# A change to a kernel

A Trainium2 kernel in Tile. Each change is traced through the code before it is run; then its result is given, and at the end why.

## The inputs

From the reference program:

~~~python
D_MODEL = 1024
BATCH = 1
SEQ = 256
DEPTH = 1
SSD_INNER = D_MODEL
SSD_HEAD_DIM = 64
SSD_HEADS = SSD_INNER // SSD_HEAD_DIM
SSD_GROUPS = 4
SSD_STATE = 128
SSD_CHUNK = 128
SSD_CONV = 4
SSD_BC = SSD_GROUPS * SSD_STATE
SSD_CONV_CH = SSD_INNER + 2 * SSD_BC
DT_MIN = 0.001
DT_MAX = 0.1
ATT_HEAD_DIM = 64
ATT_HEADS = D_MODEL // 128
ATT_INNER = ATT_HEADS * ATT_HEAD_DIM
Q_BLOCK = 128
N_GROUPS = 4
EXPERTS_PER_GROUP = 4
N_EXPERTS = N_GROUPS * EXPERTS_PER_GROUP
TOP_K = 2
EXPERT_FF = D_MODEL // 2
IN_SIZES = (SSD_INNER, SSD_CONV_CH, SSD_HEADS, ATT_INNER, ATT_INNER, ATT_INNER, ATT_HEADS, D_MODEL, D_MODEL)
N_IN = sum(IN_SIZES)
N_MOD = 6
DEEPNORM_ALPHA = (2 * DEPTH) ** 0.25
DEEPNORM_BETA = (8 * DEPTH) ** -0.25
LN_EPS = 1e-5
DEPTH_2 = 2
HEAD_DIM = 64
ROPE_THETA = 10000.0
NORM_EPS = 1e-6
QUERY_BLOCK = 128
N_MEM = 256
SWA_HEADS = 8
SWA_KV_HEADS = 2
SWA_WINDOW = 128
NSA_HEADS = 8
NSA_KV_GROUPS = 2
NSA_CMP_BLOCK = 32
NSA_CMP_STRIDE = 16
NSA_SEL_BLOCK = 64
def setup_inputs(seed=0):
    out = dict(first_inputs(seed))
    for name, value in second_inputs(seed + 1).items():
        if name != "x":
            out[name + "_2"] = value
    return out
def setup_inputs(seed=0):
    import zlib
    import numpy as np
    out = dict(_drawn_inputs(seed))
    spreads = {}
    factors = {'b_mod': 3.553,
     'conv_b': 5.441,
     'd_skip': 3.688,
     'ssd_norm_w': 4.55,
     'b_router_group': 6.046,
     'b_router_expert': 8.0,
     'swa_sinks_2': 3.651,
     'nsa_pe_k_2': 8.0,
     'mla_q_norm_2': 3.851,
     'norm_xattn_2': 3.464}
    for name, (base, spread) in spreads.items():
        noise = np.random.default_rng([zlib.crc32(name.encode()), seed]).standard_normal(out[name].shape)
        drawn = base * np.exp(spread * noise) if base else spread * noise
        out[name] = jnp.asarray(drawn.astype(out[name].dtype))
    for name, factor in factors.items():
        out[name] = (out[name] * factor).astype(out[name].dtype)
    return out
~~~

## The kernel

This version passes the check below. Parts that the changes do not touch are left out, as marked.

~~~python
from contextlib import ExitStack, contextmanager
import numpy as np
import concourse.bass as bass
import concourse.tile as tile
from concourse import mybir
F32 = mybir.dt.float32
F32R = mybir.dt.float32r
BF = mybir.dt.bfloat16
I32 = mybir.dt.int32
AF = mybir.ActivationFunctionType
ALU = mybir.AluOpType
AX = mybir.AxisListType
PSUM = bass.MemoryType.PSUM
P = 128
T = 256
D = 1024
NEG = -1e30
ALPHA = 2.0 ** 0.25
LN_EPS = 1e-5
RMS_EPS = 1e-6
FF = 2816
CST = {}
_parts = []
def _add(name, arr):
# ... lines 25 to 27 left out
    _parts.append(arr)
# ... lines 29 to 50 left out
    return u.to_broadcast(shape)
class Build:
    PAGES = {4: 21, 2: 7, 1: 5}
    RAW, HL = 6, 4
    def __init__(self, nc, tc, A, out, dbg=None, stop=None):
# ... lines 56 to 62 stand in the diff
        self.keep = []
    def a(self, kb, name, dt=F32):
        page = self.free[kb].pop(0)
        t = self.pool.tile([P, kb * 256], dt, tag=f"p{kb}_{page}", bufs=1, name=name)
        self.where[id(t)] = (kb, page)
        self.keep.append(t)
        return t
    def f(self, *tiles):
        for t in tiles:
            kb, page = self.where.pop(id(t))
            self.free[kb].append(page)
    def small(self, shape, name, bufs=2):
# ... lines 75 to 79 left out
        elif len(shape) == 4:
            v = v.rearrange("p (a b c) -> p a b c", a=shape[1], b=shape[2])
        return v
    PS = {"lin": 2, "S": 2, "tp": 1, "o": 1, "m": 2}
    def bank(self, tag, name):
        return self.ps.tile([P, 512], F32, tag=tag, bufs=self.PS[tag], name=name)
# ... lines 86 to 88 left out
    def raw(self, src, a, b):
        t = self.wp.tile([P, 2048], F32, tag="raw", bufs=self.RAW, name="raw")
        v = t[:, :a * b]
        self.lastraw = self.nc.sync.dma_start(v.rearrange("p (a b) -> p a b", a=a), src)
        return v
    def wparts(self, rv, b, pages=None):
        if self.behind:
            b0, self.behind = self.behind[0], self.behind[1:]
            with self.after(*b0):
                return self.wparts1(rv, b, pages)
        return self.wparts1(rv, b, pages)
    def wparts1(self, rv, b, pages):
        n = rv.shape[1]
        if pages is not None:
            hi, lo = self.a(4, "pwh", F32R), self.a(4, "pwl", F32R)
            pages += [hi, lo]
            hi, lo = hi[:, :n], lo[:, :n]
            self.nc.scalar.copy(hi, rv)
            self.weng.tensor_sub(lo, rv, hi.bitcast(F32))
# ... lines 108 to 115 stand in the diff
        s = max(1, 1024 // b) * b
        parts = []
        for i in range(0, a * b, s):
            parts += self.wparts(r[:, i:min(i + s, a * b)], b, pages)
        return parts
    def wpages(self, src, a, b):
        r, hi, lo = self.a(4, "pw"), self.a(4, "pwh", F32R), self.a(4, "pwl", F32R)
        self.nc.sync.dma_start(r.rearrange("p (a b) -> p a b", a=a), src)
        self.split(hi, lo, r)
        self.f(r)
        return [(hi[:, j:j + b], lo[:, j:j + b]) for j in range(0, 1024, b)], (hi, lo)
    def mm3(self, out, l, r, start, stop):
        m = self.nc.tensor.matmul
# ... lines 129 to 141 stand in the diff
        if inturn:
            todo.sort(key=lambda j: j[:2])
        for t, k, w in todo:
            self.mm3(ps[t][:, :n], [v[:, t * P:(t + 1) * P] for v in x(k)], w, k == 0, k == KT - 1)
        return ps
    def linS(self, x, KT, W, n0, b):
        ps = [self.bank("lin", f"psA{t}") for t in range(2)]
        used = []
        if isinstance(b, tuple):
            w = [self.wblk(W[:, o:o + 256].rearrange("(k p) n -> p k n", p=P), KT, 256, pages=used) for o in b]
            parts = lambda k: [(j * 256, w[j][k]) for j in range(2)]
            width = 256
        else:
            w = []
            for k0 in range(0, KT, 4):
                kk = min(4, KT - k0)
                w += self.wblk(W[k0 * P:(k0 + kk) * P, n0:n0 + b].rearrange("(k p) n -> p k n", p=P), kk, b, pages=used)
            parts = lambda k: [(0, w[k])]
            width = b
        def step(t, ks):
            n = len(parts(0))
            for j in range(n):
                for k in ks:
# ... lines 165 to 168 left out
                    m(out, xs[0], p[0], start=k == 0 and j == 0, stop=False, skip_group_check=n > 1)
                    m(out, xs[0], p[1], start=False, stop=False, skip_group_check=n > 1)
                    m(out, xs[1], p[0], start=False, stop=k == KT - 1, skip_group_check=n > 1)
        return ps, step, used
    def wB(self, KT, W, n0, r=None):
        return self.wblk(W[:, n0:n0 + 256].rearrange("(k p) n -> p k n", p=P), KT, 256, r)
    def linB(self, x, KT, W, n0, r=None, w=None):
        ps = self.bank("lin", "psB").rearrange("p (a b) -> p a b", a=2)
        w = w or self.wB(KT, W, n0, r)
        for f in range(2):
            for k in range(KT):
                self.mm3(ps[:, f, :], [v[:, f * P:(f + 1) * P] for v in w[k]], x(k), k == 0, k == KT - 1)
        return ps
    def split(self, hi, lo, src):
        return self.nc.scalar.copy(hi, src), self.nc.vector.tensor_sub(lo, src, hi.bitcast(F32))
    def newT(self, KT, name):
        n = (KT + 3) // 4
# ... lines 186 to 189 left out
    def T(self, xT):
        return lambda k: [v.rearrange("p (a b) -> p a b", a=4)[:, k % 4, :] for v in xT[k // 4]]
    def featT(self, src, KT, xT, t):
        s = slice(t * P, (t + 1) * P)
        for i in range(0, KT, 4):
            n = min(4, KT - i)
# ... lines 196 to 199 left out
            self.chain.append(self.split(h, l, pt))
    def rsq(self, src, mul, eps, n, name):
        v = self.small([P, n], name + "v")
        self.nc.gpsimd.tensor_scalar(v, src, float(mul), float(eps), op0=ALU.mult, op1=ALU.add)
# ... lines 204 to 212 left out
    def square(self, sq, n, x, out=None):
        c = slice(n * 512, (n + 1) * 512)
        self.nc.scalar.activation(sq[0][:, c] if out is None else out, x[:, c], AF.Square, accum_out=sq[1][:, n:n + 1])
        if n == 0:
            self.nc.gpsimd.tensor_scalar(sq[2], sq[1][:, 0:1], 1.0 / D, RMS_EPS, op0=ALU.mult, op1=ALU.add)
    def newsq(self):
        return [(self.a(4, "xn"), self.small([P, 2], "ssq"), self.small([P, 1], "sse")) for t in range(2)]
    def rms1(self, sq, r):
        nc = self.nc
        v = self.small([P, 1], "rv")
        nc.gpsimd.tensor_scalar(v, sq[1][:, 1:2], 1.0 / D, sq[2], op0=ALU.mult, op1=ALU.add)
# ... lines 224 to 245 left out
        self.f(g)
        return xT
    def lnstat(self, st, n, x):
        self.laststat = self.nc.vector.bn_stats(st[:, n, :], x[:, n * 512:(n + 1) * 512])
    def newst(self):
# ... lines 251 to 257 stand in the diff
        if st is None:
            st = self.small([P, 2, 6], "bst", 4)
            for n in range(2):
# ... lines 261 to 270 stand in the diff
            then(n)
    def bcast(self, kb, src, name, eng=None):
        n = src.shape[0]
        t = self.a(kb, name)
        (eng or self.nc.gpsimd).dma_start(t[:, :n], src.unsqueeze(0).to_broadcast([P, n]))
        return t
    def smax(self, S, nh, nk, nsink=None, gate=None):
# ... lines 278 to 285 left out
        for h in range(nh):
            le = nc.scalar.activation(pr[:, h, :], S[:, h, :], AF.Exp, bias=nm[:, h:h + 1], accum_out=den[:, h:h + 1])
# ... lines 288 to 298 left out
    def ptile(self, pr, nh, n, eng):
        nc = self.nc
        tp = self.bank("tp", "tp")[:, :nh * n * P].rearrange("p (a b) -> p a b", a=nh)
        for h in range(nh):
            for k in range(n):
                nc.tensor.transpose(tp[:, h, k * P:(k + 1) * P], pr[:, h, k * P:(k + 1) * P], self.ident)
        page = self.a(2, "PT")
        PT = page[:, :nh * n * P].rearrange("p (a b) -> p a b", a=nh)
        if eng == "s":
            nc.scalar.copy(PT, tp)
        else:
            nc.vector.tensor_copy(PT, tp)
        return page, PT
    def attn(self, qk, V, out, first=True, nsink=None, gate=None, swa=False):
# ... lines 313 to 315 left out
        for i, heads in ((0, (0, 1, 2, 3)), (1, (0, 1)), (1, (2, 3))):
            nk = (i + 1) * P
            nh = len(heads)
            S = self.bank("S", "S")[:, :nh * nk].rearrange("p (a b) -> p a b", a=nh)
            qk(S, heads, i, nk)
            if swa and i == 1:
                nc.tensor.matmul(S[:, :, 0:P], self.identb, self.smaskb.rearrange("p (a b) -> p a b", a=2), start=False, stop=False,
                                 skip_group_check=True)
            nc.tensor.matmul(S[:, :, i * P:nk], self.identb, mk(self.cmaskb, nh), start=False, stop=True, skip_group_check=True)
# ... lines 325 to 329 left out
        for h in range(4):
            q = o[(h % 2) * 64:(h % 2) * 64 + 64, h // 2, :]
            P0, P1 = PTs[0, 0][1], PTs[1, h // 2 * 2][1]
            nc.tensor.matmul(q[:, 0:P], V(h, 0), P0[:, h, :], start=first and h < 2, stop=True, skip_group_check=True)
            nc.tensor.matmul(q[:, P:T], V(h, 0), P1[:, h % 2, 0:P], start=False, stop=False, skip_group_check=True)
            nc.tensor.matmul(q[:, P:T], V(h, 1), P1[:, h % 2, P:T], start=False, stop=True, skip_group_check=True)
        for page, _ in PTs.values():
            self.f(page)
        return o
    def qkpairs(self, qT, kbd):
        def qk(S, heads, i, nk):
            for n, p in enumerate(sorted({h // 2 for h in heads})):
                self.nc.tensor.matmul(S[:, 2 * n:2 * n + 2, :], qT(p)[:, i * P:(i + 1) * P], kbd(p)[:, :, 0:nk],
                                      start=n == 0, stop=False, skip_group_check=True)
# ... lines 344 to 346 left out
    def osplit(self, oT, g, o):
        h, l = [v.rearrange("p (a b) -> p a b", a=4)[:, 2 * g:2 * g + 2, :] for v in oT[0]]
        self.split(h, l, o)
    def run(self):
        nc, tc, A = self.nc, self.tc, self.A
        with tc.tile_pool(name="cst", bufs=1) as self.cp, tc.tile_pool(name="w", bufs=2) as self.wp, \
                tc.tile_pool(name="sm", bufs=2) as self.sm, tc.tile_pool(name="pages", bufs=1) as self.pool, \
                tc.tile_pool(name="ps", bufs=1, space=PSUM) as self.ps:
            self.setup()
            self.kx, self.vx = {}, {}
            mT = self.memT(0)
            self.keys(0, mT)
            self.freeT(mT)
# ... lines 360 to 378 left out
    def setup(self):
        nc, A, cp = self.nc, self.A, self.cp
# ... lines 381 to 385 left out
        pt = self.bank("m", "ptc0")
# ... lines 387 to 391 left out
        self.modq = cp.tile([P, 2, 8], F32, name="modq")
# ... lines 393 to 398 left out
        nc, A, cp = self.nc, self.A, self.cp
# ... lines 400 to 406 left out
        pt = self.bank("m", "pt0")
# ... lines 408 to 420 left out
        nc, A, cp = self.nc, self.A, self.cp
# ... lines 422 to 454 left out
        self.late = mp, rr, r1, rd, d8
# ... lines 456 to 468 left out
        pt = self.bank("m", "pt1")
# ... lines 470 to 475 left out
    def after(self, *ins):
        with ExitStack() as e:
            for i in ins:
                e.enter_context(self.tc.issue_after(i.ins))
            yield
    def ropetables(self):
        nc, A, cp, C = self.nc, self.A, self.cp, self.C
# ... lines 483 to 503 left out
        nc.scalar.activation(cs, r, AF.Sin, scale=0.5)
# ... lines 505 to 514 left out
    def modps(self, j, n, acc, late=False):
        ps = self.bank("m", "psmod")
# ... lines 517 to 541 left out
    def mod01(self, j, n):
        acc = self.a(4, "macc")
# ... lines 544 to 555 left out
    def modsteps(self, j):
        acc = self.a(4, "macc")
# ... lines 558 to 567 left out
    def modendq(self, ja):
        j, acc = ja
        ps = self.bank("m", "psmod")
# ... lines 571 to 579 left out
    def modend(self, ja):
        j, acc = ja
# ... lines 582 to 584 left out
    def mod_tm(self, j, dst):
        for n in range(2):
            ps = self.bank("m", "pmod")
            for k in range(4):
                kt = n * 4 + k
                self.nc.tensor.matmul(ps[:, k * P:(k + 1) * P], self.modf[:, j, kt:kt + 1].to_broadcast([P, P]), self.ident,
                                      start=True, stop=True, skip_group_check=True)
            self.nc.scalar.copy(dst[:, n * 512:(n + 1) * 512], ps)
    def modtp(self, xn, i, tag="m"):
        pt = self.bank(tag, "ptr").rearrange("p (k n) -> p k n", k=4)
# ... lines 595 to 598 left out
        pt = self.bank("m", "ptr").rearrange("p (k n) -> p k n", k=4)
# ... lines 600 to 602 left out
    def modT(self, pt, hf, i, js, dve=True):
        for k in range(4):
            kt = i * 4 + k
# ... lines 606 to 610 left out
    def mixer1(self):
        nc, A = self.nc, self.A
        W = A["w_in"][0]
        v4 = lambda t: t.rearrange("p (a b) -> p a b", a=4)
        hT = self.newT(8, "hT")
        xn = [self.a(4, f"xn{t}") for t in range(2)]
# ... lines 617 to 625 left out
        def half(i, eng):
            for t in range(2):
                page = self.a(2, "hf")
                hf = v4(page)
                self.modT(pts[t, i], hf, i, 0, i == 1)
                h, l = [v4(v)[:, :, t * P:(t + 1) * P] for v in hT[i]]
                nc.scalar.copy(h, hf)
                eng.tensor_sub(l, hf, h.bitcast(F32))
                self.f(page)
# ... lines 635 to 666 left out
        nc.scalar.activation(e, az, AF.Exp, scale=-1.0)
# ... lines 668 to 724 left out
        ps = self.linA(x, 8, W, 4112, 512)
# ... lines 726 to 779 left out
        for g in range(4):
# ... lines 781 to 790 left out
            for j in range(2):
                ab = self.bank("S", "ab").rearrange("p (r n) -> p r n", r=2)
                for r in range(2):
                    h = g * 4 + 2 * j + r
                    nc.tensor.matmul(ab[:, r, :], self.ident[:16, h:h + 1].to_broadcast([16, P]), cumT, start=r == 0, stop=False,
                                     skip_group_check=True)
                eAp = self.a(1, "eA")
                eA = eAp.rearrange("p (r l) -> p r l", r=2)
                nc.scalar.activation(eA, ab[:, :, P:T], AF.Exp)
                nc.tensor.matmul(ab, self.identb, self.dmaskb, start=False, stop=True, skip_group_check=True)
# ... lines 801 to 806 left out
                nc.vector.tensor_mul(eA, eA, bc(Cf[:, g, P:T], 1, 2))
                for r in range(2):
                    h = g * 4 + 2 * j + r
                    o = y[r * 64:r * 64 + 64, j, :]
                    nc.tensor.matmul(o[:, 0:P], xdt[0][:, h, :], seg[:, r, 0, :], start=True, stop=True, skip_group_check=True)
                    nc.tensor.matmul(o[:, P:T], xdt[1][:, h, :], seg[:, r, 1, :], start=True, stop=False, skip_group_check=True)
                    nc.tensor.matmul(o[:, P:T], prev[:, 2 * j + r, :], eA[:, r, :], start=False, stop=True, skip_group_check=True)
                self.f(eAp, sgp)
                k = g * 2 + j
                nc.vector.scalar_tensor_tensor(G(k), xbc(k), self.dsk[:, k:k + 1], y[:, j, :], op0=ALU.mult, op1=ALU.add)
# ... lines 817 to 819 left out
        for b in range(4):
            ps = self.linB(x, 8, W, b * 256)
            zlast = nc.scalar.activation(v4(zp[b // 2])[:, 2 * (b % 2):2 * (b % 2) + 2, :], ps, AF.Silu)
        sg = [[self.a(4, f"sg{j}{t}") for t in range(2)] for j in range(2)]
        with self.after(zlast):
            self.ropetables()
        steps = self.modsteps(5)
        def step5():
            nonlocal mod5
            with self.after(self.lastraw):
                mod5 = next(steps)
        mod5 = None
        for j in (1, 0):
            for n in range(2):
                ps = self.linA(x, 8, W, 4632 + j * D + n * 512, 512)
                step5()
                for t in range(2):
                    nc.scalar.activation(sg[j][t][:, n * 512:(n + 1) * 512], ps[t], AF.Sigmoid)
# ... lines 838 to 845 left out
        nc.vector.tensor_reduce(gs, v4(sq[0]).rearrange("p k t -> p t k"), axis=AX.X, op=ALU.add)
        gs1 = self.a(1, "gs1")
        nc.vector.tensor_reduce(gs1, v4(sq[1]).rearrange("p k t -> p t k"), axis=AX.X, op=ALU.add)
        pg = self.bank("m", "pg")
        for t in range(2):
            for n, q in enumerate((gs, gs1)):
                nc.tensor.matmul(pg[:, t:t + 1], q[:, t * P:(t + 1) * P], self.ones[:, 0:1], start=n == 0, stop=n == 1)
        gss = self.small([P, 2], "gss", 1)
        nc.vector.tensor_copy(gss, pg[:, 0:2])
        grs = self.rsq(gss, 1.0 / D, LN_EPS, 2, "grs")
        gT = self.newT(8, "gT")
        for j in range(2):
            for k in range(4):
                nc.vector.tensor_scalar(v4(Gp[j])[:, k, :], v4(Gp[j])[:, k, :], self.ssdw[:, 4 * j + k:4 * j + k + 1], None, op0=ALU.mult)
            self.split(gT[j][0], gT[j][1], Gp[j])
        self.f(*xp, gs, gs1)
        for n in range(2):
            c = slice(n * 512, (n + 1) * 512)
            ps = self.linA(self.T(oT), 4, A["w_att_o"][0], n * 512, 512)
            step5()
            for t in range(2):
                nc.vector.tensor_mul(sg[1][t][:, c], sg[1][t][:, c], ps[t])
        self.freeT(oT)
        for n in range(2):
            c = slice(n * 512, (n + 1) * 512)
            ps = self.linA(self.T(gT), 8, A["w_ssd_o"][0], n * 512, 512, inturn=n == 1)
            step5()
            for t in range(2):
                v = sg[0][t][:, c]
                nc.vector.scalar_tensor_tensor(v, ps[t], grs[:, t:t + 1], v, op0=ALU.mult, op1=ALU.mult)
                nc.vector.tensor_add(sg[1][t][:, c], sg[1][t][:, c], v)
        self.freeT(gT)
        mT = self.newT(8, "mT")
        for t in range(2):
            self.featT(sg[1][t], 8, mT, t)
        c = self.chain[-4:]
        self.behind = [(), (), c[1], c[1]] + [c[3]] * 4
        with self.after(*self.chain[-1]):
            self.mT0 = self.memT(0)
        gt = self.a(4, "gt1")
        self.mod_tm(2, gt)
        g = self.bcast(4, A["ln1_g"][0], "l1g")
        b = self.bcast(4, A["ln1_b"][0], "l1b")
        st = self.newst()
        for n in range(2):
            c = slice(n * 512, (n + 1) * 512)
            ps = self.linA(self.T(mT), 8, A["w_o"][0], n * 512, 512, inturn=True)
            for t in range(2):
                nc.vector.tensor_mul(sg[0][t][:, c], ps[t], gt[:, c])
                nc.vector.scalar_tensor_tensor(sg[0][t][:, c], self.x[t][:, c], ALPHA, sg[0][t][:, c], op0=ALU.mult, op1=ALU.add)
# ... lines 896 to 907 stand in the diff
        o = self.small([P, 2, 4], name, 1)
        nc.vector.tensor_tensor(o, x, bc(mx, 2, 4), op=ALU.is_ge)
        nc.vector.tensor_mul(o, o, bc(self.C("prio"), 1, 2))
        m = self.small([P, 2], name + "m", 1)
        nc.vector.tensor_reduce(m, o, axis=AX.X, op=ALU.max)
        nc.vector.tensor_tensor(o, o, bc(m, 2, 4), op=ALU.is_equal)
        return o
    def rmax(self, x, name, op=ALU.max):
# ... lines 916 to 922 stand in the diff
        self.nchunk += 1
        if kind == "r":
            r = self.raw(src, n, b)
            return [r[:, k * b:(k + 1) * b] for k in range(n)]
        out = []
        for h, tag in enumerate(("hi", "lo")):
            m = n // 2
            t = self.wp.tile([P, 1024], F32, tag=tag, bufs=self.HL, name="wx")
            v = t.rearrange("p (a b) -> p a b", a=m)
            self.lastraw = self.nc.sync.dma_start(v, src[:, h * m:(h + 1) * m, :])
            out += [v[:, k, :] for k in range(m)]
        return out
    def moe(self):
        nc, tc, A = self.nc, self.tc, self.A
# ... lines 937 to 941 left out
        hT = [self.a(4, f"h2T{i}") for i in range(2)]
        xh = [self.a(4, f"xnh{t}", F32R) for t in range(2)]
        xl = [self.a(4, f"xnl{t}", F32R) for t in range(2)]
        pl = self.bank("o", "plog")
# ... lines 946 to 952 stand in the diff
                for k in range(4):
                    kt = i * 4 + k
                    o = v4(hT[i])[:, k, ts]
# ... lines 956 to 968 stand in the diff
        nc.vector.tensor_add(lg, pl[:, 0:40].rearrange("p (a b) -> p a b", a=2), bc(self.rb, 1, 2))
        gl = lg[:, :, 0:4]
        gm = self.rmax(gl, "gm")
        oh = self.first(gl, gm, "oh")
# ... lines 973 to 975 left out
        nc.vector.tensor_reduce(ein, pr.rearrange("p t g e -> p t e g"), axis=AX.X, op=ALU.add)
# ... lines 977 to 979 left out
        nc.vector.scalar_tensor_tensor(e2, o1, NEG, ein, op0=ALU.mult, op1=ALU.add)
# ... lines 981 to 988 left out
        for t in range(2):
            nc.tensor.matmul(pk[:, t * 16:t * 16 + 16], self.stri, sf[:, t, :], start=True, stop=t == 0, skip_group_check=True)
        nc.tensor.matmul(pk[:, 16:32], self.ones, sf[:, 0, :], start=False, stop=True, skip_group_check=True)
        rr = self.small([P, 2, 16], "rr", 1)
        nc.vector.scalar_tensor_tensor(rr, pk[:, 0:32].rearrange("p (a b) -> p a b", a=2), 1.0, sf, op0=ALU.add, op1=ALU.mult)
        nc.vector.tensor_scalar(rr, rr, -1.0, None, op0=ALU.add)
# ... lines 995 to 1000 left out
        gp = self.rmax(ex, "gp", ALU.add)
# ... lines 1002 to 1006 left out
        nc.vector.tensor_scalar(w1, d, 1.0, None, op0=ALU.add)
# ... lines 1008 to 1017 left out
        gov = self.small([P, 2, 16], "gov", 1)
        nc.vector.scalar_tensor_tensor(gov, rr, 63.5, g16, op0=ALU.is_ge, op1=ALU.mult)
        ov = self.small([P, 2, 16], "ov", 1)
        nc.vector.tensor_scalar(ov, rr, 63.5, None, op0=ALU.is_ge)
        of = self.small([P, 1], "of", 1)
        nc.vector.tensor_reduce(of, ov.rearrange("p t e -> p (t e)"), axis=AX.X, op=ALU.add)
        pf = self.bank("o", "pof")
        nc.tensor.matmul(pf[:, 0:1], self.ones, of, start=True, stop=True)
        oi = self.cp.tile([1, 1], I32, name="oi")
# ... lines 1027 to 1035 stand in the diff
        def gather(b, k):
            ps = self.bank("o" if k % 2 else "tp", "pga")
            for t in range(2):
                r = Sp[t][:, b * 512:(b + 1) * 512]
                for n, v in enumerate((xh, xl)):
# ... lines 1041 to 1051 stand in the diff
        Sf = [v.bitcast(F32) for v in Sp]
        def slots(q):
            pg = self.bank("m", "pgs")
            pt = v4(self.bank("m", "pst"))
            for j in range(2):
                e = slice(2 * (q + 4 * j), 2 * (q + 4 * j) + 2)
                for t in range(2):
                    sq = Sf[t][:, (q + 4 * j) * P:(q + 4 * j + 1) * P]
                    nc.tensor.matmul(pg[:, 2 * j:2 * j + 2], sq, g16[:, t, e], start=t == 0, stop=t == 1, skip_group_check=True)
                    nc.tensor.transpose(pt[:, 2 * j + t, :], sq, self.ident)
            for i in range(2):
                c = slice(i * 64, (i + 1) * 64)
                nc.vector.tensor_copy(gs[c, :].rearrange("p (j q) -> p q j", j=2)[:, q, :], pg[c, 0:4].rearrange("p (j i) -> p i j", i=2)[:, i, :])
# ... lines 1065 to 1088 stand in the diff
                yh, yl, yp = self.a(2, "yh", F32R), self.a(2, "yl", F32R), self.a(2, "yf")
                nc.vector.tensor_mul(yp, y[n], gt[:, n * 512:(n + 1) * 512])
                self.split(yh, yl, yp)
# ... lines 1092 to 1126 stand in the diff
                for k in range(2):
                    for n in range(2):
                        for i in range(2):
                            nc.tensor.matmul(y[n][i * 64:i * 64 + 64, :], v4(hx)[:, 2 * c + k, i * 64:i * 64 + 64], w[i][k][:, n * 512:(n + 1) * 512],
                                             start=c == 0 and k == 0, stop=c == 1 and k == 1, skip_group_check=True)
            self.f(hid, hx)
            late = y
        with self.after(self.lastraw):
            mT = self.memT(1)
            w = self.wB(8, A["w_xkv_2"][1], 0)
        self.combine(ST[1][:, 3, :], evac(late), acc, st)
        self.f(*xgp[1], *STp)
        with self.after(self.lastraw):
            g = self.bcast(4, A["ln2_g"][0], "l2g", nc.sync)
            b = self.bcast(4, A["ln2_b"][0], "l2b", nc.sync)
        self.keys(1, mT, w)
        def filler():
            self.values(1, mT)
            self.freeT(mT)
        self.filler = filler
        self.sq = self.newsq()
        for t in range(2):
# ... lines 1149 to 1158 stand in the diff
                xn = self.a(4, "xov")
                self.ln(xn, self.x[t])
                for i in range(2):
                    pt = self.modtq(xn, i)
                    for k in range(4):
                        kt = i * 4 + k
                        nc.vector.tensor_scalar(v4(hT[i])[:, k, t * P:(t + 1) * P], pt[:, k, :], self.modq[:, 1, kt:kt + 1], self.modq[:, 0, kt:kt + 1],
                                                op0=ALU.mult, op1=ALU.add)
                self.f(xn)
# ... lines 1168 to 1174 stand in the diff
                        nc.sync.dma_start(wv, A[n][0, e].rearrange("(p k) n -> p k n", k=8)[:, k0:k0 + 2, :])
                        for k in range(k0, k0 + 2):
                            for t in range(2):
                                nc.tensor.matmul(ps[t], v4(hT[k // 4])[:, k % 4, t * P:(t + 1) * P], wv[:, k - k0, :], start=k == 0, stop=k == 7)
                        self.f(w)
                    for t in range(2):
                        if j == 0:
                            nc.scalar.activation(hid[t], ps[t], AF.Silu)
                        else:
                            nc.vector.scalar_tensor_tensor(hid[t], hid[t], gov[:, t, e:e + 1], ps[t], op0=ALU.mult, op1=ALU.mult)
                for t in range(2):
                    pt = v4(self.bank("m", "ptov"))
                    for k in range(4):
                        nc.tensor.transpose(pt[:, k, :], hid[t].rearrange("p (f k) -> p k f", k=4)[:, k, :], self.ident)
# ... lines 1189 to 1195 stand in the diff
                        nc.sync.dma_start(wv, A["w_down"][0, e].rearrange("(p j) n -> p j n", j=4)[:, k0:k0 + 2, c])
                        for k in range(k0, k0 + 2):
                            for t in range(2):
                                nc.tensor.matmul(ps[t], v4(hid[t])[:, k, :], wv[:, k - k0, :], start=k == 0, stop=k == 3)
                        self.f(w)
                    for t in range(2):
                        tmp = self.a(2, "tov")
                        nc.vector.tensor_mul(tmp, ps[t], self.gt2[:, c])
                        nc.vector.tensor_add(acc[t][:, c], acc[t][:, c], tmp)
# ... lines 1205 to 1207 left out
    def combine(self, ST, y, acc, st=None):
        nc = self.nc
        for n in range(2):
            c = slice(n * 512, (n + 1) * 512)
            for t in range(2):
                ps = self.bank("o" if t else "tp", "pco")
                nc.tensor.matmul(ps, ST[:, t * P:(t + 1) * P], y[n][0], start=True, stop=False)
                nc.tensor.matmul(ps, ST[:, t * P:(t + 1) * P], y[n][1], start=False, stop=True)
                nc.vector.tensor_add(acc[t][:, c], acc[t][:, c], ps)
                if st is not None:
                    self.lnstat(st[t], n, acc[t])
        self.f(*y[0], *y[1])
    def glu(self, pg, pu):
        h = self.a(2, "hid")
        hv = h.rearrange("p (a b) -> p a b", a=2)
        self.nc.scalar.activation(hv, pg, AF.Silu)
        self.nc.vector.tensor_mul(hv, hv, pu)
        hl = self.a(4, "hhl", F32R)
        self.split(hl[:, 0:512], hl[:, 512:1024], h)
# ... lines 1227 to 1247 left out
    def tp4(self, src, dst, t, scale=1.0):
        pt = self.bank("m", "tp4").rearrange("p (a b) -> p a b", a=4)
        for k in range(4):
            self.nc.tensor.transpose(pt[:, k, :], src[:, k * P:(k + 1) * P], self.ident)
        self.nc.scalar.activation(dst.rearrange("p (a b) -> p a b", a=4)[:, :, t * P:(t + 1) * P], pt, AF.Copy, scale=scale)
    def kdiag(self, src, dst, t):
        nc = self.nc
        s = slice(t * P, (t + 1) * P)
        pt = self.bank("m", "tpk")[:, :T].rearrange("p (a b) -> p a b", a=2)
# ... lines 1257 to 1259 left out
        nc.scalar.copy(d[0:64, :, 0, s], pt[0:64])
        nc.scalar.copy(d[64:P, :, 1, s], pt[64:P])
# ... lines 1262 to 1272 left out
    def mixer2(self, l):
        nc, A = self.nc, self.A
        W = A["w_in_2"][l]
# ... lines 1276 to 1278 left out
        x = self.T(hT)
# ... lines 1280 to 1284 left out
        self.behind = [(), (), self.chain[1], self.chain[1]] + [self.chain[3]] * 4
        ps = self.linA(x, 8, W, 2072, 384, inturn=True)
# ... lines 1287 to 1293 left out
        ps = self.linA(x, 8, W, 2456, 288, tag="S")
# ... lines 1295 to 1302 left out
        ps = self.linA(x, 8, W, 0, 512)
# ... lines 1304 to 1351 left out
        ps = self.linA(x, 8, W, 512, 256)
# ... lines 1353 to 1366 left out
        ps = self.linA(x, 8, W, 1280, 512)
# ... lines 1368 to 1375 left out
        ps = self.linA(x, 8, W, 768, 512)
# ... lines 1377 to 1385 left out
        ps = self.linA(x, 8, W, 1792, 280)
# ... lines 1387 to 1396 left out
        for g in range(2):
            o = None
            for kD, vv, j in ((ksD, vsp, 1), (kwD, vwp, 2)):
                def out(o=o, g=g):
# ... lines 1401 to 1403 left out
                    for p in range(2):
                        h = g * 4 + 2 * p
                        nc.tensor.matmul(o[:, p, :], vbd[:, h:h + 2, :].rearrange("p a b -> p (a b)"), pcT, start=p == 0, stop=False,
                                         skip_group_check=True)
# ... lines 1408 to 1414 left out
        sg = {}
# ... lines 1416 to 1431 left out
        mT = self.newT(8, "mT")
# ... lines 1433 to 1435 left out
        for j in range(3):
            self.f(*sg[j])
# ... lines 1438 to 1440 left out
        self.behind = [(), (), c[1], c[1]] + [c[3]] * 4
        for n in range(2):
            c = slice(n * 512, (n + 1) * 512)
            ps = self.linA(self.T(mT), 8, A["w_out_2"][l], n * 512, 512, inturn=True)
            for t in range(2):
                nc.vector.scalar_tensor_tensor(self.x[t][:, c], ps[t], 0.5, self.x[t][:, c], op0=ALU.mult, op1=ALU.add)
                self.square(self.sq[t], n, self.x[t])
        self.freeT(mT)
        for t in range(2):
            self.dump(f"xa{l}", self.x[t], t)
    def compress(self, l, kcv, bqT, gat):
        nc, A = self.nc, self.A
# ... lines 1453 to 1479 left out
        nc.scalar.activation(th, cm, AF.Tanh, scale=0.5)
        nc.vector.tensor_scalar(sT, cm, 0.5, None, op0=ALU.mult)
        nc.vector.scalar_tensor_tensor(sT, th, 1.0, sT, op0=ALU.add, op1=ALU.mult)
# ... lines 1483 to 1496 left out
        sc = self.bank("m", "scmp")[:, 0:T].rearrange("p (t h c) -> p t h c", t=2, h=8)
        for t in range(2):
            for p in range(4):
                nc.tensor.matmul(sc[:, t, 2 * p:2 * p + 2, :], bqT.rearrange("p (a b) -> p a b", a=4)[:, p, t * P:(t + 1) * P],
                                 kbd[:, p // 2, :, :], start=True, stop=True, skip_group_check=True)
# ... lines 1502 to 1510 left out
        nc.vector.tensor_reduce(den, E, axis=AX.X, op=ALU.add)
        nc.vector.scalar_tensor_tensor(den, den, 0.0, den, op0=ALU.is_equal, op1=ALU.add)
# ... lines 1513 to 1516 left out
        pt = self.bank("m", "ptc")
        for t in range(2):
            nc.tensor.transpose(pt[:, t * P:(t + 1) * P], E[:, t, :, :].rearrange("p h c -> p (h c)"), self.ident)
        nc.scalar.copy(pcT, pt[:, 0:T])
        self.f(Ep)
        return pcT, vbdp
    def memT(self, l):
# ... lines 1524 to 1526 left out
        if self.memr is None:
            self.memr = []
            for t in range(2):
# ... lines 1530 to 1532 left out
                    self.f(junk)
                self.memr.append(self.rms1(sq[t], self.cp.tile([P, 1], F32, name=f"memr{t}")))
        return self.normT([q[0] for q in sq], self.A["norm_mem_2"][l], "memT", sq, self.nc.scalar if not self.kx else None, self.memr)
    def keys(self, l, mT, w=None):
        self.kx[l] = self.a(4, "kT")
# ... lines 1538 to 1546 stand in the diff
        self.nc.scalar.activation(self.small([P, 1], "prime"), self.ones[:, 0:1], func)
    def xattn(self, l):
        nc, A = self.nc, self.A
        v4 = lambda t: t.rearrange("p (a b) -> p a b", a=4)
# ... lines 1551 to 1553 left out
        self.behind = [self.mend, self.mend, self.chain[1], self.chain[1]]
        ps, step, used = self.linS(self.T(hT), 8, A["w_xq_2"][l], 0, 512)
        oT = self.newT(4, "oxT")
        def query(t):
            q = self.a(2, "xq")
            nc.scalar.copy(q, ps[t])
            self.tp4(q, qT, t, 128.0 ** -0.5)
            self.f(q)
        def probs(t):
            r = []
            for b in range(2):
                S = self.bank("S", "S").rearrange("p (a b) -> p a b", a=2)
                for n in range(2):
                    nc.tensor.matmul(S[:, n, :], v4(qT)[:, 2 * b + n, t * P:(t + 1) * P], v4(kT)[:, 2 * b + n, :], start=True, stop=True)
                r.append(self.smax(S, 2, T))
            return r
        def mix(t, r):
            o = self.bank("o", "oT").rearrange("p (a b) -> p a b", a=4)
            for b, (page, pr) in enumerate(r):
                PT = self.ptile(pr, 2, 2, "s" if b and t else "v")
                self.f(page)
                for n in range(2):
                    h = 2 * b + n
                    for kb in range(2):
                        nc.tensor.matmul(o[:, h, :], vx[:, kb * 512 + h * P:kb * 512 + (h + 1) * P],
                                         PT[1][:, n, kb * P:(kb + 1) * P], start=kb == 0, stop=kb == 1, skip_group_check=True)
                self.f(PT[0])
            h, l = [v.rearrange("p (a b) -> p a b", a=4)[:, :, t * P:(t + 1) * P] for v in oT[0]]
            self.split(h, l, o)
# ... lines 1583 to 1586 left out
        behind = self.chain[3]
# ... lines 1588 to 1594 left out
        self.behind = [behind] * 4
        w = [self.wblk(A["w_xo_2"][l][:, n * 512:(n + 1) * 512].rearrange("(k p) n -> p k n", p=P), 4, 512) for n in range(2)]
        for t in range(2):
            mix(t, (p0, p1)[t])
            for n in range(2):
                c = slice(n * 512, (n + 1) * 512)
                ps = self.bank("lin", f"psA{t}")
                for k in range(4):
                    self.mm3(ps, [v[:, t * P:(t + 1) * P] for v in self.T(oT)(k)], w[n][k], k == 0, k == 3)
# ... lines 1604 to 1609 left out
    def ffn(self, l):
        nc, A = self.nc, self.A
        W = A["w_gate_up_2"][l]
        hT = self.normT(self.x, A["norm_ffn_2"][l], "hT", self.sq)
        x = self.T(hT)
        self.behind = [self.pend, self.pend, self.chain[1], self.chain[1]]
        self.weng = nc.vector
        ps, step, used = self.linS(x, 8, W, 0, (0, FF))
        self.weng = nc.vector
        self.behind = [self.chain[3]] * 4
        hl = self.a(4, "hhl", F32R)
        hid = [hl]
        for t in range(2):
# ... lines 1623 to 1626 left out
            pt = self.bank("m", "pth")[:, 0:T].rearrange("p (a b) -> p a b", a=2)
# ... lines 1628 to 1630 left out
            self.split(hv[:, 0], hv[:, 1], pt)
            self.f(h)
        self.f(*used)
        for b in range(1, 11):
            pg = self.linB(x, 8, W, b * 256)
            pu = self.linB(x, 8, W, FF + b * 256)
            hid.append(self.glu(pg, pu))
        self.freeT(hT)
        acc = [[self.bank("S", f"pd0{n}") for n in range(2)], [self.bank(q, f"pd1{n}") for n, q in enumerate(("tp", "o"))]]
        todo = []
        for b in range(11):
            w = self.wblk(A["w_down_2"][l][b * 256:(b + 1) * 256, :].rearrange("(k p) n -> p k n", p=P), 2, D)
# ... lines 1643 to 1664 left out
    arrays, A = {}, {}
# ... lines 1666 to 1675 left out
~~~

## The check

Each version is built for the chip and then run in the instruction-level simulator with its race detector on. The run must end, and the outputs must be finite and agree with the reference within bounds. A version can fail by a data race, a semaphore race, a deadlock, NaN or inf, wrong values, a read of memory that it has not written, or a refusal by the build. The simulator fills memory that was never written with NaN and refuses most reads of bytes that still belong to an earlier tile. Tile gives a tile its slot at its first write; tiles of one tag take their slots in the order in which the code first writes them, while other ready work may be reordered; a deadlock over slots is found when the kernel is built.

## Change 1, to the kernel above

~~~diff
--- before.py
+++ after.py
@@ -56,7 +56,6 @@
         self.nc, self.tc, self.A, self.out, self.dbg, self.stop = nc, tc, A, out, dbg or {}, stop
         self.wsplits = []
         self.weng = nc.vector
-        self.loeng = []
         self.pre, self.chain, self.behind, self.memr = {}, [], [], None
         self.free = {kb: list(range(n)) for kb, n in self.PAGES.items()}
         self.where = {}
@@ -108,8 +107,7 @@
             return [(hi[:, j:j + b], lo[:, j:j + b]) for j in range(0, n, b)]
         hi = self.wp.tile([P, 1024], F32R, tag="hi", bufs=self.HL, name="whi")[:, :n]
         lo = self.wp.tile([P, 1024], F32R, tag="lo", bufs=self.HL, name="wlo")[:, :n]
-        self.wsplits.append((self.nc.scalar.copy(hi, rv), self.loeng.pop(0).tensor_sub(lo, rv, hi.bitcast(F32)) if self.loeng else
-                             self.nc.vector.tensor_sub(lo, rv, hi.bitcast(F32))))
+        self.wsplits.append(self.split(hi, lo, rv))
         return [(hi[:, j:j + b], lo[:, j:j + b]) for j in range(0, n, b)]
     def wblk(self, src, a, b, r=None, pages=None):
         r = self.raw(src, a, b) if r is None else r
@@ -129,13 +127,13 @@
         m(out, l[0], r[0], start=start, stop=False)
         m(out, l[0], r[1], start=False, stop=False)
         self.lastmm = m(out, l[1], r[0], start=False, stop=stop)
-    def linA(self, x, KT, W, n0, n, r=None, inturn=False, tag="lin"):
+    def linA(self, x, KT, W, n0, n, r=None, inturn=False, tag="lin", ws=None):
         ps = [self.bank(tag, f"psA{t}") for t in range(2)]
         kb = min(KT, 4)
         todo = []
         for k0 in range(0, KT, kb):
             kk = min(kb, KT - k0)
-            w = self.wblk(W[k0 * P:(k0 + kk) * P, n0:n0 + n].rearrange("(k p) n -> p k n", p=P), kk, n, r)
+            w = ws[k0:k0 + kk] if ws else self.wblk(W[k0 * P:(k0 + kk) * P, n0:n0 + n].rearrange("(k p) n -> p k n", p=P), kk, n, r)
             for t in range(2):
                 for k in range(kk):
                     todo.append((t, k0 + k, w[k]))
@@ -251,7 +249,7 @@
         return [self.small([P, 2, 6], "bst", 4) for t in range(2)]
     def lnfin(self, st):
         mv = self.small([P, 2], "bmv", 4)
-        self.nc.vector.bn_aggr(mv, st)
+        self.lastaggr = self.nc.vector.bn_aggr(mv, st)
         return mv, self.rsq(mv[:, 1:2], 1.0, LN_EPS, 1, "rs")
     def ln(self, out, x, st=None):
         nc = self.nc
@@ -261,10 +259,13 @@
                 self.lnstat(st, n, x)
         mv, r = self.lnfin(st)
         nc.vector.tensor_scalar(out, x, mv[:, 0:1], r, op0=ALU.subtract, op1=ALU.mult)
-    def lngb(self, out, v, st, g, b, then):
+    def lngb(self, out, v, st, g, b, then, mid=None):
         nc = self.nc
         mv, r = self.lnfin(st)
-        nc.vector.scalar_tensor_tensor(v, v, mv[:, 0:1], g, op0=ALU.subtract, op1=ALU.mult)
+        i = nc.vector.scalar_tensor_tensor(v, v, mv[:, 0:1], g, op0=ALU.subtract, op1=ALU.mult)
+        if mid:
+            with self.after(i):
+                mid()
         for n in range(2):
             c = slice(n * 512, (n + 1) * 512)
             nc.vector.scalar_tensor_tensor(out[:, c], v[:, c], r, b[:, c], op0=ALU.mult, op1=ALU.add)
@@ -896,12 +897,14 @@
                 self.lnstat(st[t], n, sg[0][t])
         self.freeT(mT)
         self.modend(mod5)
-        self.behind0 = [(), (self.laststat,)]
+        rv = [self.raw(A["w_xkv_2"][0][k * 512:(k + 1) * 512, 512:].rearrange("(k p) n -> p k n", p=P), 4, 512) for k in range(2)]
+        self.wv0 = self.wparts(rv[0][:, :1024], 512)
+        self.v0part = lambda i: self.wv0.extend(self.wparts(rv[i // 2][:, i % 2 * 1024:(i % 2 + 1) * 1024], 512))
         self.st2 = self.newst()
         for t in range(2):
-            self.lngb(self.x[t], sg[0][t], st[t], g, b, lambda n, t=t: self.lnstat(self.st2[t], n, self.x[t]))
+            self.lngb(self.x[t], sg[0][t], st[t], g, b, lambda n, t=t: self.lnstat(self.st2[t], n, self.x[t]),
+                      (lambda: self.v0part(1)) if t else None)
             self.dump("x1", self.x[t], t)
-        self.behind0 += [(self.laststat,)] * 2
         self.f(g, b, gt, *sg[0], *sg[1])
     def first(self, x, mx, name):
         nc = self.nc
@@ -916,7 +919,7 @@
         m = self.small([P, 2], name, 1)
         self.nc.vector.tensor_reduce(m, x, axis=AX.X, op=op)
         return m
-    CHUNKS = "rrhrh"
+    CHUNKS = "rrrrrrhhhh"
     def wchunk(self, src):
         n, b = src.shape[1:]
         kind = self.CHUNKS[self.nchunk % len(self.CHUNKS)]
@@ -946,7 +949,14 @@
         xns = []
         for t in range(2):
             xn = self.a(4, "xn")
-            self.ln(xn, self.x[t], self.st2[t])
+            mv, r = self.lnfin(self.st2[t])
+            if t:
+                with self.after(self.lastaggr):
+                    self.v0part(2)
+            i = nc.vector.tensor_scalar(xn, self.x[t], mv[:, 0:1], r, op0=ALU.subtract, op1=ALU.mult)
+            if t:
+                with self.after(i):
+                    self.v0part(3)
             ts = slice(t * P, (t + 1) * P)
             for i in range(2):
                 pt = self.modtq(xn, i)
@@ -956,13 +966,14 @@
                     if k % 2:
                         nc.vector.tensor_scalar(o, pt[:, k, :], self.modq[:, 1, kt:kt + 1], self.modq[:, 0, kt:kt + 1], op0=ALU.mult, op1=ALU.add)
                     else:
-                        nc.scalar.activation(o, pt[:, k, :], AF.Identity, scale=self.modq[:, 1, kt:kt + 1], bias=self.modq[:, 0, kt:kt + 1])
+                        lastev = nc.scalar.activation(o, pt[:, k, :], AF.Identity, scale=self.modq[:, 1, kt:kt + 1], bias=self.modq[:, 0, kt:kt + 1])
             for k in range(8):
                 nc.tensor.matmul(pl[:, t * 20:t * 20 + 20], v4(hT[k // 4])[:, k % 4, ts], wr[:, k, :], start=k == 0, stop=k == 7)
             xns.append(xn)
         self.f(wrp)
         for t, xn in enumerate(xns):
-            nc.scalar.copy(xh[t], xn)
+            with self.after(lastev):
+                nc.scalar.copy(xh[t], xn)
             nc.gpsimd.tensor_sub(xl[t], xn, xh[t].bitcast(F32))
             self.f(xn)
         lg = self.small([P, 2, 20], "lg", 1)
@@ -1027,9 +1038,7 @@
         nc.vector.tensor_scalar(of[0:1], pf[0:1, 0:1], 1.0, None, op0=ALU.min)
         nc.vector.tensor_copy(oi, of[0:1])
         self.f(*hT)
-        self.behind = self.behind0
-        self.loeng = [nc.vector, nc.vector, nc.gpsimd, nc.gpsimd]
-        self.values(0, self.mT0)
+        self.values(0, self.mT0, self.wv0)
         self.freeT(self.mT0)
         xg = [[self.a(4, f"xg{b}{i}").rearrange("p (a b) -> p a b", a=2) for i in range(4)] for b in range(2)]
         xgp = [self.keep[-8:-4], self.keep[-4:]]
@@ -1041,11 +1050,11 @@
                     nc.tensor.matmul(ps, v[t].rearrange("p (q k) -> p k q", k=8)[:, k, :], r, start=t == 0 and n == 0, stop=t == 1 and n == 1)
             o = xg[b][k // 2][:, k % 2, :]
             if k % 2:
-                nc.vector.tensor_scalar(o, ps, self.modq[:, 1, k:k + 1], self.modq[:, 0, k:k + 1], op0=ALU.mult, op1=ALU.add)
+                return nc.vector.tensor_scalar(o, ps, self.modq[:, 1, k:k + 1], self.modq[:, 0, k:k + 1], op0=ALU.mult, op1=ALU.add)
             else:
                 nc.scalar.activation(o, ps, AF.Identity, scale=self.modq[:, 1, k:k + 1], bias=self.modq[:, 0, k:k + 1])
         for k in range(8):
-            gather(0, k)
+            lastgather = gather(0, k)
         gs = self.small([P, 8], "gs", 1)
         STp = [self.a(4, f"ST{i}", F32R) for i in range(2)]
         ST = [v4(v) for v in STp]
@@ -1065,24 +1074,22 @@
             for j in range(2):
                 nc.scalar.copy(ST[j][:, q, :].rearrange("p (a b) -> p a b", a=2), pt[:, 2 * j:2 * j + 2, :])
         acc = [self.a(4, f"acc{t}") for t in range(2)]
-        for t in range(2):
-            nc.gpsimd.tensor_scalar(acc[t], self.x[t], ALPHA, 1.0, op0=ALU.mult, op1=ALU.mult)
+        with self.after(lastgather):
+            for t in range(2):
+                nc.vector.tensor_scalar(acc[t], self.x[t], ALPHA, None, op0=ALU.mult)
         gt = self.gt2 = self.a(4, "gt2")
         st = self.newst()
         self.nchunk = 0
         W = [A[n][0] for n in ("w_gate", "w_up", "w_down")]
         wgu = lambda j, e, c: W[j][e].rearrange("(p k) n -> p k n", k=8)[:, 4 * c:4 * c + 4, :]
         wdn = lambda e, c: W[2][e].rearrange("(p j) n -> p j n", j=4)[:, 2 * c:2 * c + 2, :]
-        def half(q, j):
-            ps = self.bank("lin", "pgu")
-            for c in range(2):
-                w = ready.pop(0) if ready else [self.wchunk(wgu(j, 2 * q + i, c)) for i in range(2)]
-                for k in range(4):
-                    kt = 4 * c + k
-                    for i in range(2):
-                        x = xg[q // 4][kt // 2][:, kt % 2, q % 4 * P + i * 64:q % 4 * P + i * 64 + 64]
-                        self.lastmm = nc.tensor.matmul(ps[i * 64:i * 64 + 64, :], x, w[i][k], start=kt == 0, stop=kt == 7, skip_group_check=True)
-            return ps
+        def half(q, j, c, ps):
+            w = [self.wchunk(wgu(j, 2 * q + i, c)) for i in range(2)]
+            for k in range(4):
+                kt = 4 * c + k
+                for i in range(2):
+                    x = xg[q // 4][kt // 2][:, kt % 2, q % 4 * P + i * 64:q % 4 * P + i * 64 + 64]
+                    nc.tensor.matmul(ps[i * 64:i * 64 + 64, :], x, w[i][k], start=kt == 0, stop=kt == 7, skip_group_check=True)
         def evac(y):
             r = []
             for n in range(2):
@@ -1092,35 +1099,44 @@
                 self.f(yp)
                 r.append((yh, yl))
             return r
-        late, ready = None, []
+        late = None
+        pg = self.bank("lin", "pg")
+        for c in range(2):
+            half(0, 0, c, pg)
+        slots(0)
         for q in range(8):
             if q == 4:
                 self.f(*Sp, *xh, *xl, *xgp[0])
-                ready += [[self.wchunk(wgu(0, 8 + i, c)) for i in range(2)] for c in range(2)]
-                self.overflow(oi, gov, acc)
-            pg = half(q, 0)
-            if q == 0:
-                slots(0)
-                self.mod_tm(5, gt)
-            elif q < 4:
-                gather(1, 2 * q - 2)
-            pu = half(q, 1)
-            if late:
-                self.combine(ST[(q - 1) // 4][:, (q - 1) % 4, :], evac(late), acc)
+            if q == 5:
+                self.overflow(flag, gov, acc)
+            pu = self.bank("lin", "pu")
+            for c in range(2):
+                half(q, 1, c, pu)
             hid = self.a(2, "hid")
             nc.scalar.activation(hid, pg, AF.Silu)
             nc.vector.scalar_tensor_tensor(hid, hid, gs[:, q:q + 1], pu, op0=ALU.mult, op1=ALU.mult)
-            if q < 3:
-                gather(1, 2 * q + 1)
-                slots(q + 1)
-            elif q == 3:
-                gather(1, 6)
-                gather(1, 7)
+            if q == 0:
+                self.mod_tm(5, gt)
+            if q == 1:
+                flag = nc.values_load(oi[0:1, 0:1], min_val=0, max_val=1)
+            if q < 4:
+                gather(1, 2 * q)
+            if late:
+                self.combine(ST[(q - 1) // 4][:, (q - 1) % 4, :], evac(late), acc)
+            if q < 7:
+                pg = self.bank("lin", "pg")
+                half(q + 1, 0, 0, pg)
             pt = v4(self.bank("m", "pth"))
             for k in range(4):
                 nc.tensor.transpose(pt[:, k, :], hid.rearrange("p (f k) -> p k f", k=4)[:, k, :], self.ident)
             hx = self.a(2, "hx")
             nc.scalar.copy(v4(hx), pt)
+            if q < 4:
+                gather(1, 2 * q + 1)
+            if q < 3:
+                slots(q + 1)
+            if q < 7:
+                half(q + 1, 0, 1, pg)
             y = [self.bank("S", f"yg{n}") for n in range(2)]
             for c in range(2):
                 w = [self.wchunk(wdn(2 * q + i, c)) for i in range(2)]
@@ -1149,10 +1165,9 @@
             self.lngb(self.x[t], acc[t], st[t], g, b, lambda n, t=t: self.square(self.sq[t], n, self.x[t]))
             self.dump("x2", self.x[t], t)
         self.f(g, b, gt, *acc)
-    def overflow(self, oi, gov, acc):
+    def overflow(self, flag, gov, acc):
         nc, A = self.nc, self.A
         v4 = lambda t: t.rearrange("p (a b) -> p a b", a=4)
-        flag = nc.values_load(oi[0:1, 0:1], min_val=0, max_val=1)
         with self.tc.If(flag > 0):
             hT = [self.a(4, f"hovT{i}") for i in range(2)]
             for t in range(2):
@@ -1168,7 +1183,7 @@
             for e in range(16):
                 hid = [self.a(2, f"hov{t}") for t in range(2)]
                 for j, n in enumerate(("w_gate", "w_up")):
-                    ps = [self.bank("lin", f"pov{t}") for t in range(2)]
+                    ps = [self.bank("o" if t else "tp", f"pov{t}") for t in range(2)]
                     for k0 in range(0, 8, 2):
                         w = self.a(4, "wov")
                         wv = w.rearrange("p (a b) -> p a b", a=2)
@@ -1189,7 +1204,7 @@
                     nc.scalar.copy(v4(hid[t]), pt)
                 for n in range(2):
                     c = slice(n * 512, (n + 1) * 512)
-                    ps = [self.bank("lin", f"pod{t}") for t in range(2)]
+                    ps = [self.bank("o" if t else "tp", f"pod{t}") for t in range(2)]
                     for k0 in range(0, 4, 2):
                         w = self.a(4, "wov")
                         wv = w.rearrange("p (a b) -> p a b", a=2)
@@ -1538,9 +1553,9 @@
         for b in range(2):
             ps = self.linB(self.T(mT), 8, self.A["w_xkv_2"][l], b * 256, w=None if b else w)
             self.nc.scalar.copy(self.kx[l][:, b * 512:(b + 1) * 512].rearrange("p (a b) -> p a b", a=2), ps)
-    def values(self, l, mT):
+    def values(self, l, mT, w=None):
         self.vx[l] = self.a(4, "vx")
-        ps = self.linA(self.T(mT), 8, self.A["w_xkv_2"][l], 512, 512)
+        ps = self.linA(self.T(mT), 8, self.A["w_xkv_2"][l], 512, 512, ws=w)
         for t in range(2):
             self.nc.scalar.copy(self.vx[l][:, t * 512:(t + 1) * 512], ps[t])
     def prime(self, func):
~~~

### Trace

1. Hunks in order.
 - `self.loeng` goes. `wparts1` now appends `self.split(hi, lo, rv)` (tags hi/lo, 4 slots each).
 - `linA` gets `ws`, `lngb` gets `mid`, and `lnfin` stores `lastaggr`.
 - mixer1's tail: two raw tiles `rv`, `wv0`, `v0part`; `behind0` goes.
 - `CHUNKS` becomes "rrrrrrhhhh".
 - moe LN: inlined `ln`, with `v0part(2)` and `v0part(3)`; `lastev` orders the `xh` copies.
 - `values(0, self.mT0, self.wv0)`; `gather` returns an instruction for odd k; `acc` moves to VectorE.
 - `half` takes `c, ps`. The expert loop is rotated: gate of q+1 is computed during q, `slots(0)` precedes the loop, `flag` is loaded at q=1, overflow runs at q=5.
 - Overflow's accumulators move from tag lin to tags tp and o. `values` takes `w`.

2. `split` against the old pair. `split` returns `nc.scalar.copy(hi, src), nc.vector.tensor_sub(lo, src, hi.bitcast(F32))`, the same tuple in the same order. The one printed reader of `loeng` is deleted in this hunk, and its one setter in moe is deleted too. Left-out readers cannot be checked.

3. Are the eight entries of `wv0` the right weights in the right order? `rv[k]` covers rows k*512..k*512+511 and columns 512 onward, 4 blocks of 512, so 2048 columns of a raw tile. The first part is `rv[0][:, :1024]`, giving k=0,1. `v0part(1)` is `rv[0][:, 1024:2048]`, k=2,3. `v0part(2)` is `rv[1][:, 0:1024]`, k=4,5. `v0part(3)` is `rv[1][:, 1024:2048]`, k=6,7. `linA` with KT=8, kb=4 takes `ws[0:4]` and `ws[4:8]`. `values` used n0=512, n=512 before, the same columns. The list is extended in place, so `self.wv0` holds 8 entries at the call.

4. Is `behind` empty when these parts are made? It was set to 8 entries before w_o. Each w_o `linA` makes two wblk calls of 2048 columns, two parts each; over n=0,1 that is 8 parts. The list is spent. The old moe assignment `self.behind = self.behind0` is gone, and its four users (the values parts) no longer run there.

5. Do four held hi/lo pairs jam the tag? All 4 hi and 4 lo slots are held from mixer1's tail until the matmuls of `values(0)`. Another first write of those tags in between would have to wait on a later reader in code order. Printed code between: lngb, LN, router, rank matmuls; apart from the `v0part` calls that make these same pairs, none calls `wparts` or `wchunk`. Lines 937 to 941 and some router lines are left out; the visible `wrp` is freed with `self.f`, so it is a page. The first `wchunk` comes after `values`. Raw holds 2 of 6. No jam in the printed lines.

6. Do the `after` edges close a cycle? `issue_after` adds edges only on the named instruction's engine. `mid` runs after the t=1 `scalar_tensor_tensor`, so only the `tensor_sub` of `v0part(1)` waits on it. That instruction needs `sg`, `mv`, `g`, nothing from `lo`. `lastaggr` at t=1 needs `st2[1]`; the subsequent `i` needs `mv` and `r`. `lastev` is a ScalarE instruction (k=2, i=1, t=1) needing `pt` and `modq`; the `xh` copies are later readers of `xn`, which nothing earlier awaits. The inner `for i in range(2)` reuses `i` only after its use. `lastgather` is `gather(0, 7)`, odd, hence the VectorE instruction and not None.

7. `acc` on VectorE: `tensor_scalar(acc[t], self.x[t], ALPHA, None, op0=ALU.mult)`, SBUF in and out, legal, same value as the GpSimd form times 1.0.

8. Are the gate halves complete and is their operand ready? Before the loop pg(0) gets c=0 and c=1 from `xg[0]`, filled by `gather(0, 0..7)`. At q=0: pu(0), hid, mod_tm(5), gather(1,0), new pg, half(1,0,0), pth, gather(1,1), slots(1), half(1,0,1), down. At q=3: gather(1,6) precedes half(4,0,0), which reads kt 0..3 of `xg[1]`, written at q=0 and q=1. gather(1,7) precedes half(4,0,1), which reads kt 4..7. At q=7 no new pg. Gathers 0 to 7 of block 1 are all issued once.

9. slots(q) fills gs columns q and q+4 and ST[0], ST[1] index q. slots(0) is before the loop, slots(1..3) at the end of q=0..2, ahead of `gs[:, q:q + 1]`. Column 4 came with slots(0). `combine` at q uses index q-1: written. `gt` is written by mod_tm(5) at q=0 and first read by `evac` at q=1.

10. Does lin (2 banks) deadlock? Order: psA0, psA1, pg0, pu0, pg1, pu1, ... pg1 takes pg0's slot; pg0's last reader, the Silu, is earlier in code. pu1 takes pu0's slot, read by the hid multiply earlier. Splitting pg's accumulation around other matmuls is safe: those go to tags m, tp, o. Within pg, i=0 and i=1 sit on partitions 0-63 and 64-127; the Trainium skill's PSUM page states that start clears bits only in the written quadrants, so each start leaves the other alone.

11. S banks: `late` y(q-1) is evacuated by `combine` before y(q) is written. tp and o: gather(1,2q) writes and evacuates tp, combine follows, gather(1,2q+1) uses o; each is read before the next in code.

12. Overflow at q=5. pg(5) is complete and live in lin, and pu(5) will take the other bank; the accumulators inside now use tp and o, both idle then because the gathers end at q=3 and the q=4 combine is already read. j=0's pair is read by Silu before j=1's pair. `late` y(4) stays in S, which the block does not touch. Transposes use m.

13. 2 KiB pages: hid is now live during combine: hid, yh0, yl0, yh1, yl1, yp make 6 of 7. Whether another 2 KiB page stays held through moe is in left-out lines; printed uses free theirs. Overflow holds 2 hov plus tov, with hid and hx freed. Freed `Sp, xh, xl, xgp[0]` at q=4: half(4, ...) already reads `xg[1]`, and slots and gathers are done.

14. `flag` is loaded at q=1 from `oi`, written before `values(0)`; it is used at q=5 with no printed rewrite of the register. The name is bound on the q=1 trip before q=5.

15. Chunks: a period of 6 raw and 4 h fits RAW=6 and HL=4; at most 2 chunks are pending before their matmuls, in code order. wdn h chunks give m=1, b=1024, a full tile; wgu gives m=2, b=512. `lastmm` is no longer set in `half`; no printed line reads it.

16. Weighing: no printed line shows a fault. The remaining risks are a hidden hi/lo or 2 KiB page user in left-out lines, and the long-lived flag register. The riskiest access is half(4,0,1) reading `xg[1]` kt 7, closed by `gather(1, 2 * q + 1)` standing ahead of `half(q + 1, 0, 1, pg)`. The forecast is a pass.

Verdict before the run: it passes the check (chance of passing: 82 in 100).

### Result

The version passed the check. It also gave the right result on a Trainium2 chip.

## Why change 1 passed

A near version deadlocked:

~~~text
DeadlockException: Deadlock detected!
Tile kbd_12825 (needed by I-12826, InstMemset from kernel.py::1505) is waiting for a slot of tag 's_kbd_64' of pool 'sm' (bufs=1); all of that tag's slots are held by kbd_8081.
Tile pov0_4275 (needed by I-4212, BassTileConditionalBlock from kernel.py::1171) is waiting for a slot of tag 'lin' of pool 'ps' (bufs=2); only 1 of that tag's slots is held (by pg_4146), but this control-flow block can't start until as many are free as its body uses.
[cut]
~~~

From that version to this one:

~~~diff
--- before.py
+++ after.py
@@ -1184,5 +1184,5 @@
                 hid = [self.a(2, f"hov{t}") for t in range(2)]
                 for j, n in enumerate(("w_gate", "w_up")):
-                    ps = [self.bank("lin", f"pov{t}") for t in range(2)]
+                    ps = [self.bank("o" if t else "tp", f"pov{t}") for t in range(2)]
                     for k0 in range(0, 8, 2):
                         w = self.a(4, "wov")
@@ -1205,5 +1205,5 @@
                 for n in range(2):
                     c = slice(n * 512, (n + 1) * 512)
-                    ps = [self.bank("lin", f"pod{t}") for t in range(2)]
+                    ps = [self.bank("o" if t else "tp", f"pod{t}") for t in range(2)]
                     for k0 in range(0, 4, 2):
                         w = self.a(4, "wov")
~~~

The weakest place is the call to `self.overflow(flag, gov, acc)` at `q == 5`. The rotation writes the gate bank of the next expert pair one trip early: `half(q + 1, 0, 0, pg)` and `half(q + 1, 0, 1, pg)` run at q=4. The Silu that reads that `pg` comes after the block, so one of the two `lin` banks (`"lin": 2`) is held across it.

The near version still wrote `self.bank("lin", f"pov{t}")` and `pod{t}` inside the block. Its message names the pair: `pov0_4275`, needed by the conditional block, while `pg_4146` holds one slot, and the block "can't start until as many are free as its body uses". The body uses two and one is free; `pg` is released only after the block. The rule comes from the message. The `kbd` line is likely a consequence of the stalled schedule.

This version writes `self.bank("o" if t else "tp", ...)`. Those tags have one bank each, and both are drained by then: gathers end at q=3, and the q=4 `combine` adds its banks into `acc` before the call.

In the starting kernel the call stood at `q == 4`, ahead of `pg = half(q, 0)`, so no `lin` bank was live across it; that order protected the same lines.

The trace in hindsight. The forecast was right. Step 12 decided it: it put pg(5) live in `lin` across the block and found tp and o idle, which is the clash in the near message. It did not state that the block needs all its slots before it starts.

Step 2 is false in "the same tuple": the old code took `loeng.pop(0)`, set to vector, vector, gpsimd, gpsimd, so the last two subtractions of the values weights ran on GpSimd. The difference is harmless here. Step 5 overstates the hold in "from mixer1's tail": only two of the four hi/lo pairs are made there, and `v0part(2)` and `v0part(3)` make the other two in `moe`; its conclusion does not change.

Step 16 named the `xg[1]` read as riskiest; the overflow banks were. Steps 5 and 13 rested on left-out lines for hi/lo and 2 KiB page users; the clean build settles that no slot deadlock arises there. Whether the runs took the overflow branch is not shown.

To carry over. When a loop is rotated so that a PSUM tile stays live across a Tile `If` block, count the slots of each tag that the block's body uses for tiles first written inside it against those free at its start: the message here shows that the block waits for all of them at once.
